# A change to a kernel

A Trainium2 kernel in raw Bass. Each change is traced through the code before it is run; then its result is given, and at the end why.

## The inputs

From the reference program:

~~~python
D_MODEL = 1024
BATCH = 1
SEQ = 512
DEPTH = 2
HEAD_DIM = 64
ROPE_DIMS = HEAD_DIM // 4
ROPE_THETA = 500000.0
Q_BLOCK = 128
CONV_W = 3
CONV_WIDTH = 512
DIFF_HEADS = 4
DIFF_V_DIM = 2 * HEAD_DIM
NSA_HEADS = 8
NSA_GROUPS = 2
NSA_HPG = NSA_HEADS // NSA_GROUPS
CMP_BLOCK = 32
CMP_STRIDE = 16
SEL_BLOCK = 64
SEL_TOPK = 16
N_LOCAL_SEL = 2
WINDOW = 512
PHI_HIDDEN = 128
BRANCH_WIDTH = 512
N_BRANCHES = 3
D_FF = 2816
ALPHA = (2 * DEPTH) ** 0.25
BETA = (8 * DEPTH) ** -0.25
LN_EPS = 1e-5
NEG = -1e30
BIG = 1e30
COL_SIZES = (CONV_WIDTH, CONV_WIDTH, CONV_WIDTH,
             DIFF_HEADS * 2 * HEAD_DIM, DIFF_HEADS * 2 * HEAD_DIM, DIFF_HEADS * DIFF_V_DIM,
             NSA_HEADS * HEAD_DIM, 6 * NSA_GROUPS * HEAD_DIM, N_BRANCHES * NSA_HEADS,
             N_BRANCHES * D_MODEL)
D_IN = sum(COL_SIZES)
SPLIT_POINTS = tuple(int(c) for c in np.cumsum(COL_SIZES)[:-1])
GRID_W = 64
CTX_LEN = 256
EPS = 1e-6
NEG_2 = -1e30
FOURIER_WIDTH = D_MODEL // 2
NA_KH = 8
def setup_inputs(seed=0):
    out = dict(first_inputs(seed))
    for name, value in second_inputs(seed + 1).items():
        if name != "x":
            out[name + "_2"] = value
    return out
def setup_inputs(seed=0):
    import zlib
    import numpy as np
    out = dict(_drawn_inputs(seed))
    spreads = {}
    factors = {'diff_lambda': 6.265,
     'diff_subln': 8.0,
     'nsa_cmp_pos': 7.435,
     'ffn_conv_b': 5.475,
     'ada_b_2': 2.976,
     'norm1_g_2': 8.0,
     'norm2_g_2': 6.324,
     'ev_q_norm_2': 8.0,
     'ev_k_norm_2': 8.0,
     'ev_sink_2': 8.0,
     'od_q_norm_2': 8.0,
     'od_k_norm_2': 8.0,
     'od_rel_bias_2': 25.041}
    for name, (base, spread) in spreads.items():
        noise = np.random.default_rng([zlib.crc32(name.encode()), seed]).standard_normal(out[name].shape)
        drawn = base * np.exp(spread * noise) if base else spread * noise
        out[name] = __import__('jax').numpy.asarray(drawn.astype(out[name].dtype))
    for name, factor in factors.items():
        out[name] = (out[name] * factor).astype(out[name].dtype)
    return out
~~~

## The kernel

This version passes the check below. Parts that the changes do not touch are left out, as marked.

~~~python
import math
from contextlib import ExitStack
import numpy as np
import concourse.bass as bass
from concourse import mybir
F32 = mybir.dt.float32
F32R = mybir.dt.float32r
ALU = mybir.AluOpType
ACT = mybir.ActivationFunctionType
AX = mybir.AxisListType
P = 128
D = 1024
S = 512
# ... lines 14 to 24 left out
NCMP = 31
LAM_INIT = [0.8 - 0.6 * math.exp(-0.3 * l) for l in range(DEPTH)]
def panel_plan():
# ... lines 28 to 32 left out
    def add(tag, width, fn):
        plan.append((tag, width, fn))
# ... lines 35 to 43 left out
    for l in range(DEPTH):
# ... lines 45 to 53 left out
        def phi(which, half):
            def lay(i, l=l):
                w = i["nsa_phi_w1"][l, which].reshape(16, P, 128)[half * 8:half * 8 + 8]
                return w.transpose(1, 0, 2).reshape(P, -1)
            add((("phi", which, half), l), 1024, lay)
# ... lines 59 to 162 left out
    after = np.where(p[None, :] <= p[:, None], f(0), f(NEG)).astype(f)
# ... lines 164 to 184 left out
        both = np.concatenate([cl[:h + 1], sl[h + 1:]], axis=0) * z
# ... lines 186 to 240 left out
class Rec(dict):
# ... lines 242 to 260 left out
class Lane:
    def __init__(self, sem):
        self.sem = sem
        self.after = {}
    def begin(self, eng):
        self.eng, self.n, self.seen = eng, 0, {}
    def wait_ge(self, sem, value):
        if value > self.seen.get(sem.name, 0):
            self.seen[sem.name] = value
# ... lines 270 to 277 left out
def build(nc, wts, cst1, cst2, big, par, crow, lamb, xin, xT, ctxT, relb, out):
# ... lines 279 to 285 left out
    with ctx:
# ... lines 287 to 292 left out
        ps = ctx.enter_context(nc.psum_tensor("ps", [P, 8, 512], F32))
# ... lines 294 to 296 left out
        def add(kind, **fields):
            u = Rec(fields, kind=kind, id=len(order))
            order.append(u)
            return u
# ... lines 301 to 308 left out
        def now(*which):
            return [(e, len(order) - 1) for e in which or ("pe", "act", "dve", "pool")]
        def at(token, less=0):
            where, n = token
            if where in lanes:
                return lanes[where].sem, lanes[where].after.get(n, 0) - less
# ... lines 315 to 416 left out
        def take_up(last):
            while st["split"] <= last and st["split"] < sent[0]:
# ... lines 419 to 434 left out
        def get(tag, k):
            while plan[st["at"]][0][0] == "ada" and tag[0] != "ada":
                _, l_, q_ = plan[st["at"]][0]
                ada_panel(l_, q_)
            n = st["at"]
            st["at"] += 1
            assert plan[n][0] == tag, (plan[n][0], tag)
            kind, r, _ = place[n]
            p, w = Panel(), plan[n][1]
            def view(t):
                return t[:, :w].rearrange("p (k n) -> p k n", k=k)
            pump()
            if kind:
                slot = r % NLT
                while sent[1] <= r:
                    assert light or small, (tag, "has not been loaded")
                    run_later(light, 8, True)
                    run_later(small, 1, True)
                p.w, p.v = (s_lt[slot], 16 * (r // NLT + 1)), view(LT[slot])
                def done(*tok):
                    slots[1][2][slot] = list(tok)
                    pump()
            else:
                st["got"] = r
                take_up(r)
                while lows and (r not in ready or not hook["hold"]):
                    run_later(lows, 1, True)
                take_up(r + 1)
                h = r % NHL
                p.w, p.h, p.l = ready[r], view(WH[h]), view(WL[h])
                def done(*tok):
                    hl_free[h] = list(tok)
                    take_up(st["got"] + 2)
            p.done = done
            return p
        def dense(out_, sh, sl, mh, ml, first, last, end, x, weights=None, free=()):
            return PE(add("dense", out=out_, sh=sh, sl=sl, mh=mh, ml=ml, first=first, last=last, end=end,
                          weights=weights, x=list(x), free=list(free)))
        def split(src, h, l, came, free=()):
            return DVE(add("split", src=src, h=h, l=l, came=list(came), free=[t for t in free if t]))
        def evac(dst, src, came, func=None, scale=1.0, bias=0.0, free=()):
# ... lines 476 to 504 left out
        def both_chunks(p, nk, xh, xl, ns, ring, per_k, first):
            if first:
                rows, t = fm_pair(p, nk, xh, xl, ns, ring, per_k)
                yield from rows
                p.done(t)
                return
            for m in range(2):
                r, t = fm_chunk(p, m, nk, xh, xl, ns, ring, [], per_k)
                yield r
                if m == 1:
                    p.done(t)
# ... lines 516 to 531 left out
        XX = buf("xx", [P, 8, S], M0 + 8192)
        XC = buf("xc", [P, 8, C], M0 + 12288)
# ... lines 534 to 542 left out
        for k in range(0, 8, 2):
            part = slice(k * 256, k * 256 + 512)
            first = dict(h=WH[0][:, part], raw=RAW[0][:, part], came=(s_raw[0], 16), free=[])
# ... lines 546 to 562 left out
        def ada_panel(l, q):
            if not cb_t:
                cb_t.append(evac(CB[:, :, :], CB[:, :, :], [(s_cb, 16)], ACT.Silu))
            p = get(("ada", l, q), 1)
            for n in range(2):
                half = stat()
                for a in range(2):
                    def one_(n=n, a=a, half=half):
# ... lines 571 to 573 left out
                        if n and a:
                            p.done(DVE(u))
                    later(light, 0, one_)
        def mix(l):
# ... lines 578 to 587 left out
            NQ = buf(f"nq{l}", [P, 4, S], z0 + 6144)
# ... lines 589 to 592 left out
            KCP = buf(f"kcp{l}", [P, 32], z0 + 10344)
            VCP = buf(f"vcp{l}", [P, P], z0 + 10376)
# ... lines 595 to 622 left out
            def rope_chunks(tag, dst):
                for h in range(2):
                    p = get(((tag, h), l), 8)
# ... lines 626 to 640 left out
            for h in range(2):
                p = get((("dv", h), l), 8)
# ... lines 643 to 646 left out
                p.done(t)
# ... lines 648 to 664 left out
            def phi_panel(w_, half):
                b = banks[7]
                p = get((("phi", w_, half), l), 8)
                for j in range(8):
                    jj = half * 8 + j
                    def one_(j=j, jj=jj):
                        while kp_t[w_][half] is None:
                            run_later(blocks, 1, True)
                        u = add("phi", out=b.ap[:, 0:2 * NCMP], w=p.v[:, j, :], x=KP[w_][:, jj, :, :].rearrange("p g n -> p (g n)"),
                                first=jj == 0, last=jj == 15, weights=p.w, kp=kp_t[w_][half], free=b.free if jj == 0 else [], end=j == 7)
                        if j == 7:
                            p.done(PE(u))
# ... lines 677 to 679 left out
            def second_layer(w_, b, t):
                a = evac(HG[:, w_ * 64:w_ * 64 + 2 * NCMP], b.ap[:, 0:2 * NCMP], [t], ACT.Gelu)
                h_ = [HG[:, w_ * 64 + g * NCMP:w_ * 64 + g * NCMP + NCMP] for g in range(2)]
                if w_ == 0:
                    parts, dst, src = [(b.ap[g * 64:g * 64 + 64, 0:NCMP], Q(("w2k", l)), h_[g]) for g in range(2)], KCP[:, 0:NCMP], b.ap[:, 0:NCMP]
                else:
                    parts, dst, src = [(b.ap[0:NCMP, 64 * g:64 * g + 64], h_[g], Q(("w2v", l))) for g in range(2)], VCP[0:NCMP, :], b.ap[0:NCMP, 0:P]
                def finish():
                    u = add("phi2", parts=parts, came=a)
# ... lines 689 to 693 left out
            SA = banks[3:5]
# ... lines 695 to 716 left out
            def turned(src, n, came):
                j = turn_no[0] % 2
                turn_no[0] += 1
                done, free = [], ptf[j]
                for k0 in range(0, n, 4):
# ... lines 722 to 725 left out
                    done += b.free
                return j, t, done
# ... lines 728 to 770 left out
            def cmp_item(c):
                z = {}
                def s1():
                    z["e"], w = room(256)
                    p = z["p"] = z["e"].ap[:, 0:8 * NCMP]
                    u = add("cmp_scores", s=ps[:, 3:5, 0:4 * NCMP], p=p, p_free=w, max=stat(8), came=[rt["nq"], cc_t[0]], free=SA[0].free,
                            parts=[(SA[g].ap[:, i * NCMP:i * NCMP + NCMP], NQ[g * 64:g * 64 + 64, c, i * P:i * P + P],
# ... lines 778 to 794 left out
                def s3():
                    j = z["j"]
                    u = add("cmp_out", came=z["t"] + [cc_t[0]], free=OBK.free, parts=[
# ... lines 798 to 800 left out
            def nsa_item(c, i, src):
                n, last = (i + 1) * P, (i, src) == (3, 1)
# ... lines 803 to 811 left out
                def s3():
                    j = z["j"]
                    u = add("gated_out", out=[OBK.ap[g * 64:g * 64 + 64, i * P:i * P + P] for g in range(2)], n=i + 1, last=last,
# ... lines 815 to 817 left out
                    if last:
# ... lines 819 to 841 left out
            def gate_rows(p):
# ... lines 843 to 847 left out
                p.done(t)
# ... lines 849 to 858 left out
            p = get(("kvc", l), 8)
# ... lines 860 to 864 left out
            p.done(t)
            later(turns, 4, lambda: kp_add(1, VC, vc_t))
            phi_panel(0, 0)
            p = get(("ksw", l), 8)
# ... lines 869 to 871 left out
            p.done(t)
            rope(r[0], KS[:, 1, :], "ks")
            phi_panel(0, 1)
            p = get(("vsw", l), 8)
# ... lines 876 to 879 left out
            p.done(t)
            phi_panel(1, 0)
            p = get(("ng", l), 8)
# ... lines 883 to 885 left out
            for cp in range(2):
                p = get((("ab", cp), l), 8)
# ... lines 888 to 892 left out
                p.done(t)
                if cp == 0:
                    phi_panel(1, 1)
                for c in (2 * cp, 2 * cp + 1):
                    p = get((("acv", c), l), 8)
# ... lines 898 to 901 left out
                    p.done(t)
# ... lines 903 to 929 left out
            def branch(br, y_ks, mw=None):
                for mp in range(4):
                    pg, s_ = get((("mg", br, mp), l), 8), []
                    for m in range(2):
                        r, t = fm_chunk(pg, m, 8, XH, XL, TOK, GR, xw)
                        s_.append(evac(GS[m], r[0].ap, [t], ACT.Sigmoid, free=gs_free[m]))
                        r[0].free = [s_[m]]
                    pg.done(t)
                    pb_ = get((("wb", br, mp), l), 4)
                    run_later(y_halves, force=True)
                    for m in range(2):
                        r, t = fm_chunk(pb_, m, 4, YH, YL, TOK, GR, [], y_ks)
                        mo = MG[:, 2 * mp + m, :]
                        u = add("gate", first=br == 0, m=mo, g=GS[m], y=r[0].ap, came=[s_[m], t])
# ... lines 944 to 946 left out
                    pb_.done(t)
# ... lines 948 to 954 left out
                y_ks = []
                for c in range(4):
                    later(y_halves, 1 + 3 * c, lambda c=c, Y=Y, y_ks=y_ks, came=y_t[key], free=yt: y_ks.append(
                        split(Y[:, c, :], YH[:, c, :], YL[:, c, :], [came], [free])))
                yt = branch(br, y_ks, now("pe")[0])
            layer_norm(l, 1, "wo", lambda k, i: (MH[:, k, i * P:i * P + P], ML[:, k, i * P:i * P + P]),
                       m_ks, res, [(0, 4), (4, 8)], xs_dram[0 if l == 0 else 2])
        xs_dram = [nc.dram_tensor(f"x_scratch{i}", (S, D), F32, kind="Internal").ap() for i in range(3)]
        def load_x(l, which, where, xres):
            XT = buf(f"xt{l}{which}", [P, 4, D], where)
            s_res = sem(f"s_res{l}{which}")
            add("load", dst=XT[:, :, :], src=xres.rearrange("(i p) n -> p i n", p=P), sem=s_res,
                free=now() + ([stored[0]] if stored[0] else []))
            return XT, (s_res, 16)
        nxd = [0]
        def layer_norm(l, which, tag, act_of, a_ks, xres, pieces, xkeep, piece_done=None):
            nonlocal x_ready
            XT, res = xres
            last2 = l == DEPTH - 1 and which == 2
            run_later(turns, force=True)
            TZ = [buf(f"tz{l}{which}{j}", [P, S], M0 + 30720 + 512 * j)[:, :] for j in range(3)]
            z_t = [None] * 4
            def residual_tile(half, i):
                b = banks[half * 4 + i]
                u = add("residual_ln", x=XT[:, i, half * 512:half * 512 + 512], b=b.ap, stats=RS[:, i, half * 6:half * 6 + 6],
                        came=b.w, res=res)
                b.free = [DVE(u)]
                if half:
                    u = add("ln_scale", x=XT[:, i, :], rs=RS[:, i, :], last=i == 3)
                    z_t[i] = (DVE(u), ACT_(u)) if i == 3 else (ACT_(u), ACT_(u))
            for half in range(2):
                bs = banks[half * 4:half * 4 + 4]
                for q, (k0, k1) in enumerate(pieces):
                    p = get(((tag, half, q), l), k1 - k0)
                    for i in range(4):
                        for k in range(k0, k1):
                            h_, l_ = act_of(k, i)
                            t = dense(bs[i].ap, h_, l_, p.h[:, k - k0, :], p.l[:, k - k0, :], k == 0, k == pieces[-1][1] - 1,
                                      k == k1 - 1, [a_ks[k]], p.w if k == k0 else None, bs[i].free if (q, k) == (0, k0) else ())
                            step()
                        bs[i].w = t
                        if q == len(pieces) - 1 and i < 3:
                            residual_tile(half, i)
                    if q == len(pieces) - 1:
                        residual_tile(half, 3)
                    if not half or q < len(pieces) - 1:
                        p.done(t)
                    if piece_done and half:
                        piece_done(k1, t)
            XH, XL = (XHa, XLa) if which == 1 else (XHb, XLb)
            gb = Q(("lnp", l, which))
            turned_t = [None] * 8
            def keep_busy(n):
                add("keep_busy", b=banks[7].ap[:, 3 * P:], eye=ident, n=n, free=[])
            def turn_tile(i, ks):
                for k in ks:
                    turned_t[k] = PE(add("ln_turn", out=banks[k].ap[:, i * P:i * P + P], x=XT[:, i, k * P:k * P + P], eye=ident,
                                         came=z_t[i][k // 4], less=int(i < 3 and k < 4), free=banks[k].free + [tab] if i == 0 else [], end=i == 3))
            for i in range(3):
                turn_tile(i, range(7))
            for i in range(3):
                turn_tile(i, [7])
            keep_busy(8)
            turn_tile(3, range(8))
            def parts(k):
                b = banks[k]
                return dict(b=b.ap, bias=gb[:, 8 + k:9 + k], scale=gb[:, k:k + 1], came=turned_t[k])
            tt_free = [[], [], []]
            def shift(k):
                j = 1 + k // 2 % 2
                u = add("ln_shift", t=TZ[j], t_free=tt_free[j], **parts(k))
                banks[k].free = [DVE(u)]
            def halves(k):
                if k % 2:
                    j = 1 + k // 2 % 2
                    u = add("ln_halves", t=TZ[j], h=XH[:, k, :], l=XL[:, k, :], came=banks[k].free[0])
                else:
                    j = 0
                    u = add("ln_split", t=TZ[0], t_free=tt_free[0], h=XH[:, k, :], l=XL[:, k, :], **parts(k))
                    banks[k].free = [ACT_(u)]
                x_ks[k] = DVE(u)
                tt_free[j] = [DVE(u)]
            if last2:
                def last(k, dve):
                    u = add("ln_last", x=XX[:, k, :], dve=dve, **parts(k))
                    x_ks[k] = DVE(u) if dve else ACT_(u)
                    banks[k].free = [x_ks[k]]
                early["x"] = x_ks
                for n, k in enumerate((3, 0, 4, 2, 5, 6, 1, 7)):
                    if k < 3:
# ... lines 1045 to 1055 stand in the diff
                shift(1)
                x_ks[0] = DVE(add("ln_low", t=TZ[0], h=XH[:, 0, :], l=XL[:, 0, :], came=ACT_(u)))
                tt_free[0] = [x_ks[0]]
                shift(3)
                halves(1)
                for k in range(2, 8, 2):
                    if k < 6:
                        shift(k + 3)
                    else:
                        p.done(t)
                    halves(k)
                    halves(k + 1)
            FR.n = GR.n = 0
            x_ready = x_ks[5] if last2 else x_ks[7]
            if not last2:
                pg, pb_ = get((("lng", which), l), 1), get((("lnb", which), l), 1)
                for i in range(4):
                    def gain(i=i):
                        u = add("ln_gain", x=XT[:, i, :], g=pg.v[:, 0, :], b=pb_.v[:, 0, :], g_t=pg.w, b_t=pb_.w, came=turned_t[7])
                        if i == 3:
                            pg.done(DVE(u))
                            pb_.done(DVE(u))
                            add("load", dst=xkeep.rearrange("(i p) n -> p i n", p=P), src=XT[:, :, :], sem=s_xd, free=[DVE(u)])
                            nxd[0] += 1
                            stored[0] = (s_xd, 16 * nxd[0])
                    later(small, 20 + 16 * i, gain)
        def ffn1(l):
            GH = buf(f"gh{l}", [P, NF, S], M0 + 8192, F32R)
            GL = buf(f"gl{l}", [P, NF, S], M0 + 8192 + NF * S, F32R)
            HA = buf(f"ha{l}", [P, 2, 2, S], M0 + 8192 + 2 * NF * S)
            w = fence(stores=False)
            if l == DEPTH - 1:
                early["tables"](w)
            g_ks = []
            w_, bb = Q(("fcw", l)), Q(("fcb", l))
            ha_free, g_t = [now("dve")[0], now("dve")[0]], [None, None]
            for j in range(NF):
                p = get((("up", j), l), 8)
                for m, r in enumerate(both_chunks(p, 8, XHa, XLa, TOK, FR, x_ks, j == 0)):
                    c = j + m * NF
                    b, h_ = r[0], HA[:, j % 2, m, :]
                    u = add("up_conv", b=b.ap, h=h_, taps=w_[:, 3 * c:3 * c + 3], bias=bb[:, c:c + 1], came=b.w, free=ha_free[j % 2])
                    b.free = [DVE(u)]
                def product(j=j, came=DVE(u)):
                    g_t[j % 2] = DVE(add("glu", a=HA[:, j % 2, 0, :], u=HA[:, j % 2, 1, :], came=came))
                def rounded(j=j):
                    g_ks.append(split(HA[:, j % 2, 0, :], GH[:, j, :], GL[:, j, :], [g_t[j % 2]], [stored[0] if j >= 14 else None]))
                    ha_free[j % 2] = g_ks[-1]
                later(glus, 1, product)
                later(glus, 4, rounded)
            res = load_x(l, 2, M0, xs_dram[0 if l == 0 else 2])
            layer_norm(l, 2, "dn", lambda k, i: (GH[:, k, i * P:i * P + P], GL[:, k, i * P:i * P + P]), g_ks, res,
                       DOWN, xs_dram[1], early["piece"] if l == DEPTH - 1 else None)
        s_ct2, s_big, s_xc = sem("s_ct2"), sem("s_big"), sem("s_xc")
        BT = buf("bt", [P, bw], M0 + 26624)
        HH = buf("hh", [P, 8, 768], M0 + 14336, F32R)
        HL = buf("hl", [P, 8, 768], M0 + 20480, F32R)
        SA = buf("sa", [P, 768], M0 + 32768)
        SQ = [buf("sq0", [P, 768], M0 + 34336), buf("sq1", [P, 768], M0 + 33536)]
        TT = [buf("tt0", [P, 768], M0 + 33536), buf("tt1", [P, 768], M0 + 34336)]
        GM = buf("gm", [P, 8, 2], M0 + 34304)
        BOTH = [(0, S), (S, 768)]
        rs_ap = [None, None]
        sq_free, sa_free, sa_t, sq_t = [[[], []], [[], []]], [[], []], [None, None], [None, None]
        span = ((0, S), (S, 768))
        def square(mc, j, came):
            a, b = span[j]
            dst = SA if mc == 0 else SQ[mc % 2]
            u = ACT_(add("squares", x=(XX, XC)[j][:, mc, :], q=dst[:, a:b], came=came, free=sa_free[j] if mc == 0 else sq_free[j][mc % 2]))
            if mc == 0:
                sa_t[j] = u
            elif mc < 7:
                sa_t[j] = POOL(add("square_add", a=SA[:, a:b], q=dst[:, a:b], came=[u, sa_t[j]]))
                sq_free[j][mc % 2] = [sa_t[j]]
            else:
                sq_t[j] = u
                sq_free[j][1] = []
        def root(j, b):
            a, e = span[j]
            n_ = (e - a) // P
            return mean_root(j, b, PE(add("token_sums", out=b.ap, srcs=[SA[:, a:e], SQ[1][:, a:e]], nb=n_, came=[sa_t[j], sq_t[j]], free=b.free)))
        def mean_root(j, b, u):
            n_ = (4, 2)[j]
            rs_ap[j] = stat(n_)
            u = add("rms_root", rr=stat(n_), rs=rs_ap[j], b=b.ap[:, 0:n_], came=u)
            b.free = [DVE(u)]
            return POOL(u)
        early = {}
        def early_tables(free):
            add("load", dst=CT2[:, P:], src=cst2[:, P:], sem=s_ct2, free=free)
        def early_piece(k1, t):
            if k1 == 18:
                for k in range(8):
                    square(k, 1, (s_xc, 16))
            if k1 == 14:
                add("load", dst=XC[:, :, :], src=ctxT.rearrange("(k p) t -> p k t", p=P), sem=s_xc, free=[t])
        held_sums, sum_free = [], {}
        def early_sums(n, q, rows, parts):
            key = str(q)
            if rows:
                s_ = DVE(add("squares_dve", q=q, free=sum_free.get(key, []), **rows))
            else:
                s_ = ACT_(add("squares_act", q=q, free=sum_free.get(key, []), **parts))
            held_sums.append((n, q, s_, key))
            if n:
                for n_, q_, came, key_ in held_sums:
                    u = add("early_sums", out=banks[0].ap[0:1, :], src=q_, came=came, free=banks[0].free if n_ == 0 else [],
                            first=n_ == 0, last=n_ == 7)
                    sum_free[key_] = [PE(u)]
                held_sums.clear()
            early["last"] = PE(u) if n else None
        def early_turn():
            b, row = banks[0], SA[0:1, 0:S]
            b.free = [evac(row, b.ap[0:1, :], [early["last"]])]
            u = add("row_turn", out=banks[2].ap, row=row, came=b.free[0], free=banks[2].free)
            early["rs"] = mean_root(0, banks[2], PE(u))
            early["rs_ctx"] = root(1, banks[1])
        early.update(tables=early_tables, piece=early_piece, sums=early_sums, turn=early_turn)
        def second():
            nonlocal tab
            tab, bigw = (s_ct2, 16), (s_big, 16)
            add("load", dst=BT[:, :], src=big, sem=s_big, free=now("pe", "act", "dve"))
            FR = Ring(banks[0:6])
            xr_t = [x_ready]
            rs_t = [early["rs"], early["rs_ctx"]]
            def by_row(t, c0=0, c1=64):
                return t.rearrange("p (r c) -> p c r", r=8)[:, c0:c1, :]
            def by_column(t):
                return t.rearrange("p (c r) -> p c r", r=8)
            def norm(l, which, both, grid=False):
                sh, sc_ = (0, 8) if which == 1 else (24, 32)
                gm = DVE(add("norm_gain", gm=GM, scale=MOD[:, l, sc_:sc_ + 8, :], came=mod_ready[l],
                             g=Q((f"n{which}", l)).rearrange("p (k o) -> p k o", o=1).to_broadcast([P, 8, 2])))
                n = ((0, S), (S, 768))
                td, hs = [None, None], ([], [])
                def scaled(j, k, rb):
                    t, r, b = TT[k % 2], banks[6 + j].ap, n[j][1] - n[j][0]
                    parts = [(t[:, n[j][0]:n[j][1]], (XX, XC)[j][:, k, :], GM[:, k, j:j + 1], r[:, 0:b])]
                    if grid and j == 0:
                        parts = [(by_column(t[:, n0:n1]), by_row(XX[:, k, :], c0, c1), GM[:, k, 0:1], by_row(r, c0, c1))
                                 for n0, n1, c0, c1 in ((0, 64, 56, 64), (64, S, 0, 56))]
                    first = [early["x"][k]] if (l, which, j) == (0, 1, 0) else []
                    td[k % 2] = DVE(add("norm_scale", came=[rb, gm] + first, parts=parts))
                    banks[6 + j].free = [td[k % 2]]
                def rows(j, k0, k1, rb):
                    a, b = n[j]
                    for k in range(k0, k1):
                        if k == 0:
                            scaled(j, 0, rb)
                        u = ACT_(add("norm_hi", came=td[k % 2], h=HH[:, k, a:b], t=TT[k % 2][:, a:b], shift=MOD[:, l, sh + k, j:j + 1]))
                        if k < 7:
                            scaled(j, k + 1, rb)
                        hs[j].append(DVE(add("norm_lo", came=u, h=HH[:, k, a:b], l=HL[:, k, a:b], t=TT[k % 2][:, a:b],
                                             shift=MOD[:, l, sh + k, j:j + 1])))
                def diagonal(j):
                    a, b = n[j]
                    w = (b - a) // P
                    return DVE(add("diagonal", d=SA[:, a:b].rearrange("p (k n) -> p k n", k=w), came=rs_t[j], eye=ident.rearrange(
                        "p (o n) -> p o n", o=1).to_broadcast([P, w, P]), r=rs_ap[j].rearrange("p (k o) -> p k o", o=1).to_broadcast([P, w, P])))
                def spread(j, d):
                    a, b = n[j]
                    sa_free[j] = [PE(add("spread", out=banks[6 + j].ap[:, 0:b - a], ones=K2("ones"), d=SA[:, a:b], came=d, free=banks[6 + j].free))]
                    return sa_free[j][0]
                if rs_t[0] is None:
                    rs_t[0] = root(0, banks[6])
# ... lines 1221 to 1226 stand in the diff
                    rows(0, 2, 5, rb)
                    d1 = diagonal(1)
                    rows(0, 5, 8, rb)
                    if grid:
                        rc = []
                        def ctx_row(k):
                            if k == 0:
                                rc.append(spread(1, d1))
                            rows(1, k, k + 1, rc[0])
                        rs_t[:] = [None, None]
                        return hs, ctx_row
                    def ctx_rows():
                        rows(1, 0, 8, spread(1, d1))
                    later(turns, 10, ctx_rows)
                else:
                    rows(0, 2, 8, rb)
                rs_t[:] = [None, None]
                return hs
            def residual(b, mc, j, l, which, sums=True, grid=False):
                g0 = 16 if which == 1 else 40
                gate = MOD[:, l, g0 + mc, j:j + 1]
                u = add("residual", came=b.w, part=(by_column(b.ap), gate, by_row(XX[:, mc, :])) if grid else
                        (b.ap[:, 0:(S, C)[j]], gate, (XX, XC)[j][:, mc, :]))
                b.free = [DVE(u)]
                xr_t[:] = [DVE(u)]
                if sums:
                    square(mc, j, DVE(u))
            def project(p, ms, nk, xh, xl, per_k, l, which, both, sums, grid=False, ring=FR):
                def part(m, j):
                    (b,), t = fm_chunk(p, m, nk, xh, xl, [BOTH[j]], ring, [], per_k)
                    residual(b, ms[m], j, l, which, sums, grid)
                    return t
                todo = [(m, j) for m in range(len(ms)) for j in range(1 + both)]
                if both and sums and ms[-1] == 7:
                    todo.sort(key=lambda x: (x[0] // 2, x[1]))
                for m, j in todo:
                    if both and sums and (ms[m], j) == (7, 1):
                        rs_t[0] = root(0, banks[6])
                    t = part(m, j)
                p.done(t)
            def ffn2(l, ns):
                both = len(ns) == 2
                h_ks = norm(l, 2, both)
                e = ns[-1][1]
                GH = buf(f"g2h{l}", [P, 8, 768], M0, F32R)
                GL = buf(f"g2l{l}", [P, 8, 768], M0 + 26624, F32R)
                TG = [buf(f"tg{l}{i}", [P, 768], [M0 + 6144, M0 + 6912][i]) for i in range(2)]
                tg_free = [now("dve")[0], now("dve")[0]]
                for part, (j0, j1) in enumerate(PARTS):
                    prev = now("pe")[0]
                    g_ks = []
                    for j in range(j0, j1):
                        p = get((("gu", j), l), 8)
                        halves = both_chunks(p, 8, HH, HL, ns, FR, h_ks, j == 0)
                        tg = TG[j % 2]
                        for b, (n0, n1) in zip(next(halves), ns):
                            b.free = [evac(tg[:, n0:n1], b.ap[:, 0:n1 - n0], [b.w], ACT.Silu, free=[tg_free[j % 2]])]
                            a = b.free[0]
                        for b, (n0, n1) in zip(next(halves), ns):
                            u = add("up_times", t=tg[:, n0:n1], b=b.ap[:, 0:n1 - n0], came=[a, b.w])
                            b.free = [DVE(u)]
                        assert next(halves, None) is None
                        g_ks.append(split(tg[:, 0:e], GH[:, j - j0, 0:e], GL[:, j - j0, 0:e], [DVE(u)], [prev]))
                        tg_free[j % 2] = g_ks[-1]
                    for m in range(8 if part < 2 else 7):
                        p = get((("wd", part, m), l), j1 - j0)
                        ms = [m] if m < 6 or part < 2 else [6, 7]
                        project(p, ms, j1 - j0, GH, GL, g_ks, l, 2, both, part == 2 and l == 0)
                        if part == 2 and l == 1:
                            add("load", dst=out[ms[0] * P:ms[-1] * P + P, :].rearrange("(k p) t -> p k t", p=P),
                                src=XX[:, ms[0]:ms[-1] + 1, :], sem=s_out, free=list(xr_t))
            U = [buf(f"u{i}", [P, 256], M0 + 33536 + 256 * i) for i in range(3)]
            UQ = [buf(f"uq{i}", [P, 256], M0 + 34336 + 256 * i) for i in range(2)]
            TURN, turn_t = [buf(f"turn{i}", [P, 4, 2, 64], M0 + 29440 + 512 * i) for i in range(2)], [None]
            class Heads:
                def __init__(self, ring, lags=None, u=U, uq=UQ):
                    self.ring, self.lags, self.U, self.UQ = ring, lags, u, uq
                    self.n = 0
                    self.row = []
                    self.u_free, self.q_free = [[] for _ in u], [[] for _ in uq]
# ... lines 1307 to 1365 left out
            def attend(pairs, PB, PTB, sets, turn_banks, stages=((0, 0), (1, 1), (4, 5), (2, 3), (3, 4))):
# ... lines 1367 to 1369 left out
                def pair(n, it):
# ... lines 1371 to 1373 left out
                    def s1():
                        b, c1 = SR2.next(), max(w, 512)
                        parts = [[(b.ap[:, g * c1 + o_:g * c1 + o_ + k[g].shape[-1]], it["q"][g], k[g]) for o_, k in it["k"]] for g in range(2)]
                        if w == 640:
                            a, e = parts
                            groups = [[a[0], e[3], a[1], e[4], *a[2:]], e[:3]]
                        else:
                            groups = [[x for two in zip(*parts) for x in two]]
# ... lines 1382 to 1413 left out
                    def s4():
                        if it["last"]:
# ... lines 1416 to 1429 left out
            def even():
# ... lines 1431 to 1446 left out
                for m, r in enumerate(both_chunks(get((("ef", 0), 0), 8), 8, HH, HL, BOTH, FR, h_ks, True)):
# ... lines 1448 to 1450 left out
                for q in (0, 2, 1):
                    p = get((("eqkv", q), 0), 8)
                    for i in range(6):
                        b, t = tm_bank(p, i, h_ks, FR)
                        if i == 5:
                            p.done(t)
# ... lines 1457 to 1471 left out
                def channels(g):
                    y, cs, sn = 1 - g % 2, B("fcs")[:, 0:P], B("fcs")[:, P:2 * P]
                    a_ks[y] = []
                    for n0, n in ((0, 512), (512, 256)):
                        b, x, h = DR.next(), FT[:, g, n0:n0 + n], n // 2
                        for i in range(n // P):
                            parts = [(b.ap[:, i * P:i * P + P], x[:, i * P:i * P + P], cs if i * P < h else sn)]
                            if i * P == h:
                                parts.append((b.ap[0:1, h:h + P], x[:, h:h + 1], cs))
                            t = PE(add("dft_channels", parts=parts, came=[fold_t[g][n0 > 0], bigw], free=b.free if i == 0 else []))
# ... lines 1482 to 1486 left out
                def tokens(g):
                    y = 1 - g % 2
                    for j, (name, n0, n) in enumerate((("fl", 0, 512), ("fc", 512, 256))):
                        b, f = DR.next(), B(name).rearrange("p (i n) -> p i n", n=n)
                        for i in range(n // P):
                            t = PE(add("dft_tokens", out=b.ap[:, 0:n], came=a_ks[y][j], free=b.free if i == 0 else [],
                                       parts=[(AF[y][:, n0 + i * P:n0 + i * P + P], f[:, i, :], i == 0, (i + 1) * P == n)]))
# ... lines 1494 to 1502 left out
                for c in range(4):
                    for i in range(6):
                        halves = [slice(g * 64, g * 64 + 64) for g in range(2)]
                        if i < 4:
                            blocks = {0: [1, 0, 4, 5], 3: [3, 4, 5, 2]}.get(i, [i - 1, i + 1, i, 4, 5])
                            w0 = {0: 4, 3: 0}.get(i, 3) * P
# ... lines 1509 to 1515 left out
                        pairs.append(dict(
# ... lines 1517 to 1522 left out
                            last=i in (3, 5), finish=finish))
# ... lines 1524 to 1529 left out
                p = get((("ef", 1), 0), 8)
# ... lines 1531 to 1534 left out
                p.done(t)
# ... lines 1536 to 1543 left out
                for q in range(2):
                    p = get((("eo", 0, q), 0), 4)
# ... lines 1546 to 1549 left out
                    p.done(t)
# ... lines 1551 to 1553 left out
                for q in range(2):
                    p = get((("eo", 1, q), 0), 4)
                    project(p, range(4 * q, 4 * q + 4), 4, OH, OL, o_ks, 0, 1, True, True)
            def odd():
# ... lines 1558 to 1666 left out
                for g in range(4):
                    hook["hold"] = 6 if g else 0
                    p = get((("oqkv", g), 1), 8)
                    firsts = tm_first(p, h_ks, Ring(SB + [banks[0], banks[3]])) if g == 0 else []
                    for i in range(4):
                        b, t = (firsts[i], firsts[i].w) if firsts else tm_bank(p, i, h_ks, ring)
                        if i == 3:
                            p.done(t)
# ... lines 1675 to 1688 left out
                    p = get((("oqkv", 4 + g), 1), 8)
                    for i in range(6):
                        b, t = tm_bank(p, i, h_ks, ring)
                        if i == 5:
                            p.done(t)
                        hd.push(b, t, i, 4, None, False, place_k(g, i), False)
                    p = get((("oqkv", 8 + g), 1), 8)
# ... lines 1696 to 1706 left out
                    p.done(t)
# ... lines 1708 to 1711 left out
                for q in range(4):
                    p = get((("oo", 0, q), 1), 6)
# ... lines 1714 to 1722 left out
                p = get((("oo", 1, 0), 1), 2)
# ... lines 1724 to 1734 left out
        def pe_program(T, pe):
            def matmul(*a, **kw):
                return T.matmul(*a, skip_group_check=True, **kw)
            for u in order:
                kind = u.kind
                if kind == "dense":
# ... lines 1741 to 1748 left out
                    i = T.matmul(u.out, u.sl, u.mh, start=False, stop=u.last)
# ... lines 1750 to 1777 left out
                elif kind == "phi":
# ... lines 1779 to 1782 left out
                    i = matmul(u.out, u.w, u.x, start=u.first, stop=u.last)
                    if u.end:
                        i.then_inc(*pe.inc())
                elif kind == "phi2":
                    pe.wait_ge(*prm)
                    pe.wait_ge(*at(u.came))
                    for o_, s, m in u.parts:
# ... lines 1790 to 1800 left out
                elif kind == "cmp_scores":
                    for t in u.came + u.free:
                        pe.wait_ge(*at(t))
                    for o_, q, k in u.parts:
# ... lines 1805 to 1821 left out
                elif kind == "cmp_out":
                    for t in u.came + u.free:
                        pe.wait_ge(*at(t))
                    for o_, v, p in u.parts:
                        i = matmul(o_, v, p, start=True, stop=False)
                    i.then_inc(*pe.inc())
                elif kind == "gated_out":
# ... lines 1829 to 1831 left out
                    for k in range(u.n):
                        for g in range(2):
                            i = matmul(u.out[g], u.v[g][k], u.p[g][:, k * P:k * P + P], start=False, stop=u.last and k == u.n - 1)
# ... lines 1835 to 1849 left out
                elif kind == "early_sums":
# ... lines 1851 to 1853 left out
                    matmul(u.out, ONE, u.src, start=u.first, stop=u.last).then_inc(*pe.inc())
# ... lines 1855 to 1867 left out
                elif kind == "dft_channels":
                    for t in u.came + u.free:
                        pe.wait_ge(*at(t))
                    for o_, x, f in u.parts:
                        i = T.matmul(o_, x, f, start=True, stop=True)
                    i.then_inc(*pe.inc())
                elif kind == "dft_tokens":
# ... lines 1875 to 1877 left out
                    for a, f, first, last in u.parts:
                        i = matmul(u.out, a, f, start=first, stop=last)
# ... lines 1880 to 1897 left out
        def act_program(A, act):
            for u in order:
# ... lines 1900 to 1947 left out
                elif kind == "ln_scale":
                    act.wait_ge(*at(POOL(u)))
                    for half in range(int(u.last), 2):
# ... lines 1951 to 1953 left out
                elif kind == "ln_last":
# ... lines 1955 to 2019 left out
        def dve_program(V, dve):
# ... lines 2021 to 2038 left out
            for u in order:
# ... lines 2040 to 2150 left out
                elif kind == "ln_scale":
# ... lines 2152 to 2154 left out
                    if u.last:
                        dve.wait_ge(*at(POOL(u), 1))
                        ts(u.x[:, 0:512], u.x[:, 0:512], u.rs[:, 12:13], u.rs[:, 15:16], ALU.subtract, ALU.mult)
                elif kind == "ln_last":
# ... lines 2159 to 2206 left out
                elif kind == "norm_scale":
                    for t in u.came:
                        dve.wait_ge(*at(t))
                    for o_, x, g, r in u.parts:
# ... lines 2211 to 2275 left out
        def pool_program(G, pool):
# ... lines 2277 to 2284 left out
            for u in order:
# ... lines 2286 to 2307 left out
                elif kind == "ln_scale":
                    pool.wait_ge(*at(DVE(u), int(u.last)))
                    inv_sqrt(u.rs[:, 15:16], u.rs[:, 14:15])
                    ts(u.rs[:, 14:15], u.rs[:, 12:13], u.rs[:, 15:16], -1.0, ALU.mult, ALU.mult)
                elif kind == "rotations":
# ... lines 2313 to 2317 left out
                    for to, g in u.to:
                        c, s_ = (to[:, :, i, :].rearrange("p t (a s n) -> p t a s n", a=2, s=2) for i in range(2))
                        g = g.rearrange("p (o a s n) -> p o a s n", o=1, a=2, s=2)
                        for y in range(2):
                            tt(c[:, :, :, y, :], cos, g[:, :, :, y, :].to_broadcast([P, 4, 2, 16]), ALU.mult)
                            tt(s_[:, :, :, y, :], sin, g[:, :, :, 1 - y, :].to_broadcast([P, 4, 2, 16]), ALU.mult)
                        ts(s_[:, :, :, 0, :], s_[:, :, :, 0, :], -1.0, None, ALU.mult)
# ... lines 2325 to 2371 left out
def host_arrays(i):
# ... lines 2373 to 2380 left out
    return dict(
# ... lines 2382 to 2396 left out
~~~

## The check

Each version is built for the chip and then run in the instruction-level simulator with its race detector on. The run must end, and the outputs must be finite and agree with the reference within bounds. A version can fail by a data race, a semaphore race, a deadlock, NaN or inf, wrong values, a read of memory that it has not written, or a refusal by the build. The simulator fills memory that was never written with NaN and refuses most reads of bytes that still belong to an earlier tile. The race detector takes semaphore waits and drains, with what follows from them, as order. Queue order serves between TensorE's matmuls and transposes, except in the row-tile case below; on another engine it does not order a compute instruction's write after an earlier compute instruction's read, whatever the distance. It also counts as data races, when nothing orders them, two engines on one PSUM bank and 32-partition quadrant, reads included; two matmuls from different row tiles of one tiling mode into one bank and quadrant; and two Pool instructions in which different Q7 cores both read or both write the same 16 partitions, the cores being counted from each operand's start partition. A wait on an engine's compute instruction covers its earlier compute instructions. Most reads of SBUF or PSUM bytes last written under another tensor's name are refused, padding included.

## Change 1, to the kernel above

~~~diff
--- before.py
+++ after.py
@@ -1045,11 +1045,14 @@
                         last(k, True)
                         early["sums"](n, SQ[k % 2][:, 0:S], dict(x=XX[:, k, :], came=x_ks[k]), None)
                     else:
-                        early["sums"](n, TZ[k % 2], None, parts(k))
+                        early["sums"](n, TZ[k % 3], None, parts(k))
+                last(6, False)
+                for k in (3, 4):
+                    last(k, True)
                 early["turn"]()
-                for k in (6, 7, 3, 4, 5):
+                for k in (7, 5):
                     last(k, False)
-                p.done(t)
+                early["done"] = lambda: p.done(t)
             else:
                 u = add("ln_first", t=TZ[0], h=XH[:, 0, :], **parts(0))
                 banks[0].free = [DVE(u)]
@@ -1221,6 +1224,8 @@
                 d0 = diagonal(0)
                 rb = spread(0, d0)
                 rows(0, 0, 2, rb)
+                if (l, which) == (0, 1):
+                    early["done"]()
                 if both:
                     if rs_t[1] is None:
                         rs_t[1] = root(1, banks[7])
~~~

### Trace

1. The diff, in order.
 - `early["sums"]` for k≥3: scratch `TZ[k % 2]` becomes `TZ[k % 3]`, which brings in TZ[2] at M0+31744..32255.
 - `last(6, False)` then `last(3, True)`, `last(4, True)` now precede `early["turn"]()`. XX chunks 3 and 4 and banks 3 and 4 move from ACT to DVE.
 - After the turn only k=7 and k=5 remain on ACT.
 - `p.done(t)` becomes the closure `early["done"]`, called in `norm` after `rows(0, 0, 2, rb)` for (0, 1).

2. Scratch slots. The loop order is 3, 0, 4, 2, 5, 6, 1, 7. ACT squares now use TZ0 (k=3), TZ1 (4), TZ2 (5), TZ0 (6), TZ1 (7). Is a slot rewritten before PE reads it? `held_sums` flushes at every n≥1 and sets `sum_free[key_] = [PE(u)]`. TZ0's sum is emitted at n=1 and its rewrite comes at n=5. TZ1's sum is at n=2 and its rewrite at n=7. Both rewrites carry the PE token in `free`.

3. First write of TZ[2]. With NF·S = 22·512 = 11264, HA starts at M0+30720, so TZ[2] lies on HA[:,1,0,:], last read by the j=21 split. Its `free` is empty. However, `parts(5)` carries `turned_t[5]`, a PE instruction after the "dn" matmuls, whose `x` is `[a_ks[k]]` and includes that split. The old reads therefore precede the write. The square fills all 512 columns before its sum reads them. This place is ordered.

4. Deferred release. Could WH/WL be refilled early, or never? Delaying `done` delays new splits. `p` and `t` keep their last "dn" values, since the last2 branch fetches no further panel. `norm(0, 1)` calls the closure before its remaining rows. `rs_t[0]` is already set by `early["rs"]`. The opening of `even` (lines 1431 to 1446) is left out. The printed lines show no circular wait.

5. Bank 0 and the turn. The first sum is emitted at n=1, after `last(0, True)` set `banks[0].free`, and takes that token. `early_turn` writes bank 2 after `x_ks[2]`, and `root(1, banks[1])` takes the free token of bank 1. `last(6, False)` reads bank 6 on the engine that squared it. `x_ready` is `x_ks[5]`, an ACT token that does not cover DVE's XX chunks 3 and 4. `norm_scale` is itself given `early["x"][k]` per chunk, so those reads are covered.

6. Banks 3 and 4 now have two readers: `squares_act` with `**parts(k)` on ACT, and `ln_last` on DVE. The Trainium skill's PSUM page says ScalarE and VectorE reads of one bank and quadrant collide, reads against reads included. Is DVE ordered after each ACT square? `parts(k)` gives `ln_last` only `came=turned_t[k]`, a PE turn that precedes both readers.

7. Bank 3. DVE's run is last0, squares0, last2, squares2, last1, squares1, last3, last4. squares0 uses SQ0 with no free token. squares2 (n=3) reuses SQ0, so its `free` is PE's sum for n=1. PE ran the n=0 sum before it, and that sum waited on ACT's k=3 square. Hence DVE has transitively passed ACT's read of bank 3, and `last(3, True)` is ordered.

8. Bank 4. ACT squares k=4 at n=2, and its PE sum follows the n=1 sum. The wait in squares2 reaches only the n=1 sum and does not cover n=2. squares1 uses SQ1, whose key has no entry, so `free` is []. last1 and last3 wait only on old turns. No printed DVE wait reaches ACT's k=4 square before `last(4, True)` reads bank 4. Nor does ACT wait on this DVE instruction before that square, which is emitted earlier.

9. Could something else supply the edge? The turn's evacuation waits on the last sum but is emitted after both DVE calls. The deferred `done` adds no DVE work between them. The DVE body of `ln_last` is largely left out. Its printed fields carry only the turn token, since `last` passes no `free` and no ACT token.

10. Weighing. The scratch rotation, panel release and bank 3 are ordered. Bank 4 has a DVE read and an ACT read over all quadrants with no path between them. Elapsed time may separate them, but a detector that goes by waits should report it. The arithmetic is unchanged, so the forecast is a PSUM bank race on bank 4.

Verdict before the run: it fails with a data race (chance of passing: 24 in 100).

### Result

The version failed with a data race.

~~~text
PsumBankConflict: PSUM bank conflict (core 0): DVE READ(ps) and the earlier Activation READ(ps) both use PSUM bank 4, partitions 0-31, and nothing orders them: the earlier instruction is Activation instruction #1030 and engine DVE is only synchronized with Activation instructions through #1029.
Prior Instruction I-23020 : ACT Activation wait:S[done_pe]>=831 out=[dt.float32@tz121_151_set:[[512, 128], [1, 512]]] in=[dt.float32@ps_set+2048:[[4096, 128], [1, 512]], dt.float32@par_59_set+886:[[1028, 128], [1, 1]], dt.float32@par_59_set+878:[[1028, 128], [1, 1]], 0] func=ActivationFunctionType.Square  update:S[done_act]++1
Current Instruction I-30375 : DVE TensorScalarPtr wait:S[done_dve]>=1948 out=[dt.float32@xx_67_set+2048:[[4096, 128], [1, 512]]] in=[dt.float32@ps_set+2048:[[4096, 128], [1, 512]], dt.float32@par_59_set+878:[[1028, 128], [1, 1]], dt.float32@par_59_set+886:[[1028, 128], [1, 1]]] op0=AluOpType.mult reverse0=False op1=AluOpType.add reverse1=False apply_transpose=False is_tensor_scalar_addr=False is_scalar_tensor_tensor=False is_tensor_tensor_scan=False negate_second_output=False  update:S[done_dve]++1
~~~

## Trying a fix

Step 8 found this fault. Activation #1030, the earlier instruction (I-23020, Square into `tz121`), is the k=4 square. DVE's I-30375, `last(4, True)`, reads the same bank 4, synchronized only through #1029. DVE's came token must cover that square.

~~~diff
--- before.py
+++ after.py
@@ -1047,4 +1047,6 @@
                     else:
                         early["sums"](n, TZ[k % 3], None, parts(k))
+                        if k < 5:
+                            turned_t[k] = now("act")[0]
                 last(6, False)
                 for k in (3, 4):
~~~

After each square of banks 3 and 4, `turned_t[k]` becomes an ACT token covering it, and `last` passes that on as `came`. The square itself waited on the turn, so that order is kept. Neither square waits on these later DVE reads, so no cycle is visible. Risks are the left-out `ln_last` handler, likely waiting on `came` as usual, and a later race from the moved release. They weigh little. Chance of passing: 84 in 100.

The patched version passed the check.

The run confirms that an ACT token taken just after each square closes the race and leaves no other for the check; the patched version was not run on a chip. It cures the fault: `last(4, True)` now waits for its square, giving up only the forbidden overlap. The k=3 token adds no order beyond step 7's chain. The forecast guessed at the left-out `ln_last` handler; the pass fits that guess.

## Why change 1 failed

The deciding rule is on the Trainium skill's PSUM page: ScalarE and VectorE reads of one bank and quadrant at once raise `PSUM_COLLISION`, and colliding reads mostly return wrong data. Before the change both reads of bank 4 were on ACT, so one engine made them in turn. A chip would be harmed if the two overlapped. Several DVE instructions come before this read, so an overlap may be rare (not run).

The trace in hindsight. The forecast was right, and by the true cause. Step 8 decided it, and step 7's chain for bank 3 fits the point up to which the message has DVE synchronized. Step 4 rested on left-out lines at the opening of `even`, and step 9 on the left-out DVE body of `ln_last`. The message closes the second: DVE had no order after the chunk 4 square. The patched version keeps the `TZ[k % 3]` rotation and the deferred `early["done"]`, so the order that step 3 found and the doubt that step 4 left open are both settled for the check. The trace named no second fault.

To carry over. When a PSUM read moves from ACT to DVE, list every access to the same bank and quadrant that stays on the old engine, and find a wait or a chain of waits that orders each one before or after the moved read. A token for the bank's writer does not order two readers, and a chain through reused scratch may cover one bank but miss the next.
